# A change to a kernel

A Trainium2 kernel in Tile. Each change is traced through the code before it is run; then its result is given, and at the end why.

## The inputs

From the reference program:

~~~python
D_MODEL = 1024
BATCH = 1
SEQ = 512
DEPTH = 2
EPS = 1e-6
D_FF = 4 * D_MODEL
CONV_CH = D_MODEL // 2
CONV_WIDTH = 31
ATTN_HEAD_DIM = 64
ATTN_HEADS = (D_MODEL // 2) // ATTN_HEAD_DIM
ATTN_WIDTH = ATTN_HEADS * ATTN_HEAD_DIM
MOBA_BLOCK = 256
MOBA_TOP_K = 3
MOBA_Q_CHUNK = 32
AB_IN_WIDTH = 2 * CONV_CH + 3 * ATTN_WIDTH
AB_OUT_WIDTH = CONV_CH + ATTN_WIDTH
LRU_WIDTH = D_MODEL
LRU_HEADS = 8
LRU_BLOCK = LRU_WIDTH // LRU_HEADS
LRU_CONV_WIDTH = 4
LRU_C = 8.0
N_EVEN = (DEPTH + 1) // 2
N_ODD = DEPTH // 2
CHUNK = 64
N_META = 16
ROPE_THETA = 10000.0
A_HEADS = 4
A_DK = 128
A_DV = 128
A_CONV = 4
B_HEADS = 4
B_DH = 128
IDX_HEADS = 8
IDX_DIM = 64
TOPK_MAX = 256
TOPK_DIV = 4
Q_BLOCK = 64
D_FF_2 = 2816
FFN_CONV = 3
A_WIDTH = A_HEADS * A_DV
B_WIDTH = B_HEADS * B_DH
IN_SPLITS = (A_HEADS * A_DK, A_HEADS * A_DK, A_WIDTH, A_WIDTH, A_HEADS, A_HEADS,
             B_WIDTH, B_DH, B_DH, IDX_HEADS * IDX_DIM, IDX_DIM, IDX_HEADS)
IN_COLS = sum(IN_SPLITS)
def setup_inputs(seed=0):
    out = dict(first_inputs(seed))
    for name, value in second_inputs(seed + 1).items():
        if name != "x":
            out[name + "_2"] = value
    return out
def setup_inputs(seed=0):
    import zlib
    import numpy as np
    out = dict(_drawn_inputs(seed))
    spreads = {}
    factors = {'ab_ln_g': 3.021,
     'ab_ln_b': 5.101,
     'c_b_r': 8.0,
     'c_b_i': 8.0,
     'a_out_norm_2': 5.944,
     'q_norm_2': 8.0,
     'k_norm_2': 8.0,
     'kidx_norm_2': 5.868,
     'norm_ffn_2': 2.877}
    for name, (base, spread) in spreads.items():
        noise = np.random.default_rng([zlib.crc32(name.encode()), seed]).standard_normal(out[name].shape)
        drawn = base * np.exp(spread * noise) if base else spread * noise
        out[name] = __import__('jax').numpy.asarray(drawn.astype(out[name].dtype))
    for name, factor in factors.items():
        out[name] = (out[name] * factor).astype(out[name].dtype)
    return out
~~~

## The kernel

This version passes the check below. Parts that the changes do not touch are left out, as marked.

~~~python
import math
from contextlib import ExitStack
import numpy as np
import concourse.bass as bass
import concourse.tile as tile
from concourse import mybir
F32 = mybir.dt.float32
F32R = mybir.dt.float32r
I32 = mybir.dt.int32
AF = mybir.ActivationFunctionType
ALU = mybir.AluOpType
AX = mybir.AxisListType
PSUM = bass.MemoryType.PSUM
P = 128
D = 1024
KB = D // P
S = 512
META = 16
T2 = S + META
EPS = 1e-6
NEG = -1.0e30
SQ2PI = math.sqrt(2.0 / math.pi)
class K:
    def __init__(self, ctx, tc, a):
        self.tc, self.nc, self.a = tc, tc.nc, a
        self.V, self.S, self.G, self.PE = tc.nc.vector, tc.nc.scalar, tc.nc.gpsimd, tc.nc.tensor
        self.cp = ctx.enter_context(tc.tile_pool(name="const", bufs=1))
        self.xp = ctx.enter_context(tc.tile_pool(name="xp", bufs=1))
        self.sp = ctx.enter_context(tc.tile_pool(name="sp", bufs=2))
        self.wp = ctx.enter_context(tc.tile_pool(name="wp", bufs=2))
        self.lo = tc.nc.vector
        self.pending = None
        self.n = 0
    def name(self, s):
        self.n += 1
        return f"{s}_{self.n}"
    def t(self, pool, shape, tag, dt=F32, bufs=None):
        kw = {} if bufs is None else {"bufs": bufs}
        return pool.tile(shape, dt, name=self.name(tag), tag=tag, **kw)
    def setup(self):
        nc, cp = self.nc, self.cp
        self.ident = cp.tile([P, P], F32, name="ident")
        nc.sync.dma_start(self.ident, self.a["c_ident"])
        self.ones = cp.tile([P, P], F32, name="ones")
        self.G.memset(self.ones, 1.0)
    def load_vectors(self, groups):
        nc = self.nc
        self.vec = {}
        for gi, rows in enumerate(groups):
# ... lines 50 to 57 left out
            c = self.cp.tile([P, P], F32, name=f"vcols{gi}")
            self.S.copy(c[:, :n], ps[:, :n])
            for name, ap, cnt in rows:
                self.vec[name] = (c, self.vec[name][1])
    def col(self, name, i):
        c, n = self.vec[name]
        return c[:, n + i:n + i + 1]
    def cols(self, name, i, n):
        c, o = self.vec[name]
        return c[:, o + i:o + i + n]
    def aux(self, tag="a"):
        return self.t(self.pp, [P, 512], tag, bufs=2)
    def weight(self, ap, kb, cols, lo_engine=None):
        raw = self.t(self.wp, [P, KB * P], "wraw", bufs=3)
        hi = self.t(self.wp, [P, KB * P], "whi", F32R)
        lo = self.t(self.wp, [P, KB * P], "wlo", F32R)
        n = kb * cols
        self.nc.sync.dma_start(raw[:, :n].rearrange("p (k c) -> p k c", k=kb),
                               ap.rearrange("(k p) c -> p k c", p=P))
        self.S.copy(hi[:, :n], raw[:, :n])
        (lo_engine or self.lo).tensor_tensor(lo[:, :n], raw[:, :n], hi[:, :n].bitcast(F32), op=ALU.subtract)
        r = lambda x: x[:, :n].rearrange("p (k c) -> p k c", k=kb)
        return r(hi), r(lo)
    def mm(self, T):
        if T == S:
            if self.wide:
                ps = self.t(self.pp, [P, 2, 512], "mm", bufs=2)[:, 0, :]
            else:
                ps = self.t(self.pp, [P, 512], "mm", bufs=2)
            return ps, [(ps, 0, S)], ps
        ps = self.t(self.pp, [P, 2, 512], "mm", bufs=2)
        h = T2 // 2
        return ps[:, :, :h], [(ps[:, 0, :h], 0, h), (ps[:, 1, :h], h, T2)], ps
    def v3(self, x, T):
        return x if T == S else x.rearrange("p (a t) -> p a t", a=2)
    def dense(self, w, parts, T, evac, first=0, order=None):
        kb = len(parts)
        for b in range(w.shape[1] // P):
            view, halves, ps = self.mm(T)
            n = 0
            for k0 in range(0, kb, KB):
                k1 = min(kb, k0 + KB)
                wh, wl = self.weight(w[P * k0:P * k1, P * b:P * b + P], k1 - k0, P)
                for k in order or range(k0, k1):
                    xh, xl = parts[k]
                    for wt, xt in ((wh, xh), (wh, xl), (wl, xh)):
                        for o, t0, t1 in halves:
                            self.PE.matmul(o, lhsT=wt[:, k - k0, :], rhs=xt[:, t0:t1],
                                           start=n == 0, stop=n == 3 * kb - 1)
                        n += 1
            self.flush()
            evac(first + b, view)
    def flush(self):
        if self.pending:
            f, self.pending = self.pending, None
            f()
    def split(self, x, hi, lo, lo_engine=None, hi_engine=None):
        if hi_engine is self.V:
            self.V.tensor_copy(hi, x)
        else:
            self.S.copy(hi, x)
        (lo_engine or self.V).tensor_tensor(lo, x, hi.bitcast(F32), op=ALU.subtract)
    def norm_begin(self, T):
        self.xparts = [(self.t(self.xp, [P, T2], f"xh{k}", F32R)[:, :T],
                        self.t(self.xp, [P, T2], f"xl{k}", F32R)[:, :T]) for k in range(KB)]
        self.sacc = self.t(self.xp, [P, T2], "sacc")[:, :T]
    def norm_block(self, kb, gain, T):
        x = self.x[kb][:, T2 - T:]
        hi, lo = self.xparts[kb]
        self.S.activation(hi, x, AF.Copy, scale=gain)
        self.V.scalar_tensor_tensor(lo, x, gain, hi.bitcast(F32), op0=ALU.mult, op1=ALU.subtract)
        if kb == 0:
            self.S.activation(self.sacc, x, AF.Square)
        else:
            sq = self.t(self.sp, [P, T2], "sq")[:, :T]
            self.S.activation(sq, x, AF.Square)
            (self.V if kb == KB - 1 else self.G).tensor_tensor(self.sacc, self.sacc, sq, op=ALU.add)
    def rsqrt(self, x, shape, tag):
        V = self.V
        y = self.t(self.sp, shape, tag + "y")
        u = self.t(self.sp, shape, tag + "u")
        yi, xi = y.bitcast(I32), x.bitcast(I32)
        V.tensor_scalar(yi, xi, 1, None, op0=ALU.logical_shift_right)
        V.tensor_scalar(yi, yi, -1.0, float(0x5f3759df), op0=ALU.mult, op1=ALU.add)
        for _ in range(3):
            V.tensor_tensor(u, y, y, op=ALU.mult)
            V.scalar_tensor_tensor(u, u, -0.5, x, op0=ALU.mult, op1=ALU.mult)
            V.scalar_tensor_tensor(y, u, 1.5, y, op0=ALU.add, op1=ALU.mult)
        return y
    def tok_tiles(self, T):
        off = T - S
        r = [(i, off + P * i, P) for i in range(S // P)]
        return r + ([(4, 0, META)] if off else [])
    def col_sums(self, acc, T, scale, bias):
        ps = self.aux()
        for i, t0, n in self.tok_tiles(T):
            self.PE.matmul(ps[:n, i:i + 1], lhsT=acc[:, t0:t0 + n], rhs=self.ones[:, 0:1], start=True, stop=True)
        c = self.t(self.sp, [P, 5], "csum")
        if T != S:
            self.G.memset(c, 1.0)
            self.V.tensor_scalar(c[:META, 4:5], ps[:META, 4:5], scale, bias, op0=ALU.mult, op1=ALU.add)
        self.V.tensor_scalar(c[:, :4], ps[:, :4], scale, bias, op0=ALU.mult, op1=ALU.add)
        return c if T != S else c[:, :4]
    def spread(self, r, T, tag):
        dg = self.t(self.sp, [P, 4, P], "diag", bufs=1)
        self.V.tensor_tensor(dg, self.ident[:, None, :].to_broadcast([P, 4, P]),
                             r[:, :4, None].to_broadcast([P, 4, P]), op=ALU.mult)
        ps = self.aux()
        self.PE.matmul(ps, lhsT=self.ones, rhs=dg.rearrange("p a b -> p (a b)"), start=True, stop=True)
        bc = self.t(self.xp, [P, T2], tag)[:, :T]
        self.S.copy(bc[:, T - S:], ps)
        if T != S:
            dm = self.t(self.sp, [META, META], "diagm", bufs=1)
            self.V.tensor_scalar(dm, self.ident[:META, :META], r[:META, 4:5], None, op0=ALU.mult)
            pm = self.aux()
            self.PE.matmul(pm[:, :META], lhsT=self.ones[:META, :], rhs=dm, start=True, stop=True)
            self.S.copy(bc[:, :META], pm[:, :META])
        return bc
    def norm_end(self, T):
        c = self.col_sums(self.sacc, T, 1.0 / D, EPS)
        self.rT = self.rsqrt(c, list(c.shape), "rn")
        self.rbc = self.spread(self.rT, T, "rbc")
    def load_x(self, nxt):
        nc = self.nc
        self.x = [self.t(self.xp, [P, T2], f"x{k}") for k in range(KB)]
        nxt.begin()
        with self.tc.tile_pool(name="xin", bufs=1) as xi:
            xin = [self.t(xi, [P, D], f"xin{i}") for i in range(4)]
            for i in range(4):
                nc.sync.dma_start(xin[i], self.a["x"][0, P * i:P * i + P, :])
            for k in range(KB):
                ps = self.aux()
                for i in range(4):
                    self.PE.transpose(ps[:, P * i:P * i + P], xin[i][:, P * k:P * k + P], self.ident)
                self.V.tensor_copy(self.x[k][:, META:], ps)
                nxt.block(k)
        nxt.end()
    def residual(self, nb, ps, T, half=False):
        x = self.x[nb][:, T2 - T:]
        self.V.scalar_tensor_tensor(self.v3(x, T), ps, 0.5 if half else 1.0, self.v3(x, T), op0=ALU.mult, op1=ALU.add)
    def mixer_ab(self, nxt):
        a, V, S_, G, PE = self.a, self.V, self.S, self.G, self.PE
        w_in, w_out = a["ab_w_in"][0], a["ab_w_out"][0]
        with ExitStack() as es:
            mp = es.enter_context(self.tc.tile_pool(name="ab", bufs=1))
            wk = es.enter_context(self.tc.tile_pool(name="abw", bufs=2))
# ... lines 204 to 213 left out
            def ev_val(b, ps):
                V.tensor_tensor(val[b], ps, self.rbc, op=ALU.mult)
            def ev_gate(b, ps):
                g = self.t(wk, [P, S], "gate")
                V.tensor_tensor(g, ps, self.rbc, op=ALU.mult)
                S_.activation(g, g, AF.Tanh, scale=0.5)
                G.memset(z[b][:, :30], 0.0)
                V.scalar_tensor_tensor(z[b][:, 30:], g, 1.0, val[b], op0=ALU.add, op1=ALU.mult)
            def conv(b):
                cacc[b] = self.t(mp, [P, S], f"val{b}")
                for j in range(31):
                    w = cw[:, j * 4 + b:j * 4 + b + 1]
                    if j == 0:
                        V.tensor_scalar(cacc[b], z[b][:, 0:S], w, None, op0=ALU.mult)
                    else:
                        V.scalar_tensor_tensor(cacc[b], z[b][:, j:j + S], w, cacc[b], op0=ALU.mult, op1=ALU.add)
# ... lines 230 to 235 left out
            def ev_qk(b, ps):
                V.tensor_tensor(qk[b], ps, self.rbc, op=ALU.mult)
            def ev_v(b, ps):
                t = self.t(wk, [P, S], "gate")
                V.tensor_tensor(t, ps, self.rbc, op=ALU.mult)
                pt = self.aux("b")
                for i in range(4):
                    PE.transpose(pt[:, P * i:P * i + P], t[:, P * i:P * i + P], self.ident)
                for i in range(4):
                    S_.copy(vt[i][:, P * b:P * b + P], pt[:, P * i:P * i + P])
            def scores(p, i):
                W = P * (i + 1)
# ... lines 248 to 263 left out
            def values(p, i, s, m):
                W = P * (i + 1)
# ... lines 266 to 323 left out
            def ev(nb, ps):
                self.residual(nb, ps, S)
                nxt.block(nb)
            self.dense(w_out, yp, S, ev, order=[4, 5, 6, 7, 0, 1, 2, 3])
            nxt.end()
    def mlp1(self, l, nxt):
        a, V, S_, G = self.a, self.V, self.S, self.G
        w_up, w_down = a["w_up"][l], a["w_down"][l]
        with ExitStack() as es:
            hp = es.enter_context(self.tc.tile_pool(name="hid", bufs=1))
            wk = es.enter_context(self.tc.tile_pool(name="hidw", bufs=2))
# ... lines 335 to 339 left out
                def up(b, ps):
                    t = self.t(wk, [P, S], "relu")
                    S_.activation(t, ps, AF.Relu)
                    V.tensor_tensor(t, t, t, op=ALU.mult)
                    self.split(t, *hid[b], hi_engine=V)
# ... lines 345 to 349 left out
                def down(nb, ps):
                    t = self.t(wk, [P, S], "down")
                    V.tensor_tensor(t, ps, r2, op=ALU.mult)
                    V.tensor_tensor(self.x[nb][:, META:], self.x[nb][:, META:], t, op=ALU.add)
                    if half:
                        nxt.block(nb)
                self.dense(w_down[2048 * half:2048 * half + 2048, :], hid, S, down)
            nxt.end()
    def mixer_c(self, nxt):
        a, V, S_, G, PE = self.a, self.V, self.S, self.G, self.PE
        w_in, w_out = a["c_w_in"][0], a["c_w_out"][0]
        with ExitStack() as es:
            mp = es.enter_context(self.tc.tile_pool(name="lru", bufs=1))
            wk = es.enter_context(self.tc.tile_pool(name="lruw", bufs=2))
# ... lines 364 to 408 left out
            def ev_g(b, ps):
                g = self.t(wk, [P, S], "gg")
                u = self.t(wk, [P, S], "gu")
                V.tensor_tensor(g, ps, self.rbc, op=ALU.mult)
                S_.activation(u, g, AF.Square)
                V.tensor_scalar(u, u, 0.044715 * SQ2PI, SQ2PI, op0=ALU.mult, op1=ALU.add)
                G.tensor_tensor(u, u, g, op=ALU.mult)
                S_.activation(u, u, AF.Tanh)
                V.scalar_tensor_tensor(g, u, 1.0, g, op0=ALU.add, op1=ALU.mult)
                V.scalar_tensor_tensor(g, g, 0.5, h[b], op0=ALU.mult, op1=ALU.mult)
                yp[b] = (self.t(mp, [P, S], f"wt{b}", F32R), self.t(mp, [P, S], f"yl{b}", F32R))
                self.split(g, *yp[b])
            self.dense(w_in[:, 0:1024], self.xparts, S, ev_g)
            nxt.begin()
            def ev(nb, ps):
                self.residual(nb, ps, S)
                nxt.block(nb)
            self.dense(w_out, yp, S, ev)
            nxt.end()
    def softplus(self, pool, x, sign, shape):
        V, S_ = self.V, self.S
# ... lines 430 to 435 left out
        V.tensor_tensor(e, e, x, op=ALU.min)
        S_.activation(e, e, AF.Exp)
        V.tensor_scalar(u, e, 1.0, None, op0=ALU.add)
        S_.activation(l, u, AF.Ln)
        V.tensor_scalar(d, u, 1.0, None, op0=ALU.subtract)
        V.tensor_scalar(r, d, 0.0, None, op0=ALU.is_equal)
        V.tensor_tensor(l, l, r, op=ALU.add)
        V.tensor_tensor(d, d, r, op=ALU.add)
        V.reciprocal(d, d)
        V.tensor_tensor(l, l, d, op=ALU.mult)
        V.tensor_tensor(l, l, e, op=ALU.mult)
        V.tensor_scalar(r, x, sign, 0.0, op0=ALU.mult, op1=ALU.max)
        V.tensor_tensor(r, r, l, op=ALU.add)
        return r
    def load_meta(self):
        with self.tc.tile_pool(name="meta", bufs=1) as mp:
            m = self.t(mp, [META, D], "meta")
            self.nc.scalar.dma_start(m, self.a["meta_tokens_2"])
            ps = self.aux()
            for k in range(KB):
                self.PE.transpose(ps[:, META * k:META * k + META], m[:, P * k:P * k + P], self.ident[:META, :META])
            for k in range(KB):
                self.S.copy(self.x[k][:, :META], ps[:, META * k:META * k + META])
    def turn_begin(self):
        self.norm_begin(T2)
        self.gg = self.t(self.xp, [P, KB], "gg")
        self.V.tensor_tensor(self.gg, self.cols("final_norm", 0, KB), self.cols("norm_mix", 0, KB), op=ALU.mult)
        self.sacc1 = self.t(self.xp, [P, T2], "sacc1")[:, :S]
    def turn_block(self, kb):
        S_, V, G = self.S, self.V, self.G
# ... lines 466 to 476 left out
        S_.activation(s1, x, AF.Square)
        if kb:
            G.tensor_tensor(self.sacc, self.sacc, sq, op=ALU.add)
            G.tensor_tensor(self.sacc1, self.sacc1, s1, op=ALU.add)
    def turn_end(self):
        V = self.V
        r1 = self.rsqrt(self.col_sums(self.sacc1, S, 1.0 / D, EPS), [P, 4], "rf")
        c = self.col_sums(self.sacc, T2, 1.0 / D, 0.0)
        q = self.t(self.sp, [P, 4], "r1sq")
        V.tensor_tensor(q, r1, r1, op=ALU.mult)
        V.tensor_tensor(c[:, :4], c[:, :4], q, op=ALU.mult)
        V.tensor_scalar(c, c, EPS, None, op0=ALU.add)
        rT = self.rsqrt(c, [P, 5], "rn")
        V.tensor_tensor(rT[:, :4], rT[:, :4], r1, op=ALU.mult)
        self.rT = rT
        self.rbc = self.spread(rT, T2, "rbc")
        f = self.spread(r1, S, "sacc1")
        for k in range(KB):
            x = self.x[k][:, META:]
            V.scalar_tensor_tensor(x, x, self.col("final_norm", k), f, op0=ALU.mult, op1=ALU.mult)
    def rope(self, raw, tab, rot, out, pool):
        h = T2 // 2
        t = self.t(pool, [P, T2], "ac")
        for a in range(2):
            ps = self.aux()
            c = slice(h * a, h * a + h)
            self.PE.matmul(ps[:, :h], lhsT=rot, rhs=raw[:, c], start=True, stop=True)
            self.V.tensor_tensor(t[:, c], ps[:, :h], tab[1][:, c], op=ALU.mult)
        self.G.tensor_tensor(raw, raw, tab[0], op=ALU.mult)
        self.V.tensor_tensor(out, raw, t, op=ALU.add)
    def mixer_2(self, l, nxt):
        a, V, S_, G, PE, nc = self.a, self.V, self.S, self.G, self.PE, self.nc
        w_in = a["w_in_2"][l]
        H4 = range(4)
        tiles = [(4, 0, META)] + [(i, META + P * i, P) for i in range(4)]
        with ExitStack() as es:
            pool = lambda name, bufs=1, e=es: e.enter_context(
                self.tc.tile_pool(name=f"{name}{l}", bufs=bufs, reuse_waits="tile"))
# ... lines 515 to 537 left out
            G.memset(sq5, 1.0)
            def ev_iq(b, ps):
                raw = self.t(wk, [P, 3 + T2], "ax")[:, :T2]
                S_.copy(self.v3(raw, T2), ps)
                self.rope(raw, tabI, self.rotI, iq[b], wk)
            def squares(ps, h, wantp):
                q = self.t(wk, [P, T2], "sqq")
                S_.activation(self.v3(q, T2), ps, AF.Square)
                for i, t0, n in tiles:
                    PE.matmul(wantp[:n, 5 * h + i:5 * h + i + 1], lhsT=q[:, t0:t0 + n], rhs=self.ones[:, 0:1],
                              start=True, stop=True)
            def ev_qk(name, h, out):
                def ev(b, ps):
                    hh = h + b
                    p5 = self.aux("b")
                    squares(ps, 0, p5)
                    V.tensor_copy(sq5[:, hh, :4], p5[:, :4])
                    V.tensor_copy(sq5[:META, hh, 4:5], p5[:META, 4:5])
                    raw = self.t(wk, [P, 3 + T2], "ax")[:, :T2]
                    S_.activation(self.v3(raw, T2), ps, AF.Copy, scale=self.col(name, l))
                    self.rope(raw, tabA, self.rotA, out[b], wk)
                return ev
            def ev_v(b, ps):
                rT = self.rT
                raw = self.t(wk, [P, 3 + T2], "ax")[:, :T2]
                S_.copy(self.v3(raw, T2), ps)
                for i, t0, n in tiles:
                    pv = self.aux("b")
                    PE.transpose(pv[:n, :P], raw[:, t0:t0 + n], self.ident)
                    S_.activation(vt[:n, i, :], pv[:n, :P], AF.Copy, scale=rT[:n, i:i + 1])
            self.dense(w_in[:, 2824:3336], self.xparts, T2, ev_iq)
            xd = self.xd
            for b in range(KB):
                nc.scalar.dma_start(xd[l, b], self.x[b])
            self.dense(w_in[:, 2568:2696], self.xparts, T2, ev_qk("k_norm", 4, [kT]))
            self.dense(w_in[:, 2056:2568], self.xparts, T2, ev_qk("q_norm", 0, qT))
            self.dense(w_in[:, 2696:2824], self.xparts, T2, ev_v)
            raw = self.t(self.wp, [P, KB * P], "wraw", bufs=3)
            hi = self.t(self.wp, [P, KB * P], "whi", F32R)
            lo = self.t(self.wp, [P, KB * P], "wlo", F32R)
            r3 = lambda x: x[:, :640].rearrange("p (k c) -> p k c", k=KB)
# ... lines 579 to 629 left out
            V.scalar_tensor_tensor(iw, st[:, :, 72:80], 512.0 ** -0.5, rT[:, :, None].to_broadcast([P, 5, 8]),
                                   op0=ALU.mult, op1=ALU.mult)
            V.scalar_tensor_tensor(sq5, sq5, 1.0 / P, rr[:, None, :].to_broadcast([P, 5, 5]), op0=ALU.mult, op1=ALU.mult)
            V.tensor_scalar(sq5, sq5, EPS, None, op0=ALU.add)
            f5 = self.rsqrt(sq5, [P, 5, 5], "f5")
            qsc = self.t(sm, [P, 5, 5], "qsc")
            V.tensor_tensor(qsc, f5, rT[:, None, :].to_broadcast([P, 5, 5]), op=ALU.mult)
            kbc = self.spread(qsc[:, 4, :], T2, "sacc")
            V.tensor_tensor(kT, kT, kbc, op=ALU.mult)
            qn = self.t(sm, [P, 5, 4], "qn")
            qp = self.t(sm, [P, 5, 4], "qp")
            V.tensor_scalar(qp, qsc[:, :4, :].rearrange("p h i -> p i h"), P ** -0.5, None, op0=ALU.mult)
            V.tensor_scalar(qn, qp, -1.0, None, op0=ALU.mult)
            score = [None] + [self.t(ap, [P, P * (i + 1)], f"score{i}") for i in range(1, 4)]
            for i in range(1, 4):
                W = P * (i + 1)
                sc = score[i]
# ... lines 647 to 683 left out
            def ev_z(b, ps):
                z = self.t(wk, [P, T2], "ac")
                t = self.t(wk, [P, T2], "sqq")
                V.tensor_tensor(self.v3(z, T2), ps, self.v3(self.rbc, T2), op=ALU.mult)
                S_.activation(t, z, AF.Tanh, scale=0.5)
                V.scalar_tensor_tensor(sz[b], t, 1.0, z, op0=ALU.add, op1=ALU.mult)
# ... lines 690 to 693 left out
            def select(i):
                W = P * (i + 1)
# ... lines 696 to 715 left out
            def attend(i, t0, n):
                W = META if n == META else META + P * (i + 1)
# ... lines 718 to 763 left out
            T = lambda n: self.t(sm, T54, n)
# ... lines 765 to 809 left out
            def hn(x, n):
                return x[:n, :4 * n].rearrange("p (h c) -> p h c", h=4)
            def h128(x, n):
                return x[:n].rearrange("p (h c) -> p h c", h=4)
            def dn_prep(i, t0, n):
# ... lines 815 to 860 left out
                X, XT = d("X"), d("XT")
# ... lines 862 to 900 left out
                for h in H4:
                    PE.matmul(pw[:, h, :], lhsT=kbe[:n, h, :], rhs=XT[:n, h, :n], start=True, stop=True)
                wT = kbe
                S_.copy(wT[:, :, :n], pw)
                prep[i] = (u, wT, qkT)
            state, n_step = [None], [0]
            def dn_step(i, t0, n):
                u, wT, qkT = prep[i]
                d = lambda tag, bufs=None: self.t(dp, [P, 4, P], tag, bufs=bufs)
                b4 = lambda x, m: x[:n, i, :, None].to_broadcast([n, 4, m])
                st_ = state[0]
                xt = lambda b: self.t(self.xp, [P, T2], f"x{b}")[:, :512].rearrange("p (h c) -> p h c", h=4)
                kd, new = xt(4 + n_step[0] % 2), xt(6 + n_step[0] % 2)
                n_step[0] += 1
                pk = h128(self.aux("b"), n)
                for h in H4:
                    PE.transpose(pk[:, h, :], k2[h][:, t0:t0 + n], self.ident)
                for h in H4:
                    S_.activation(kd[:n, h, :], pk[:, h, :], AF.Copy, scale=kd_[:n, i, h:h + 1])
                if st_ is not None:
                    p1 = h128(self.aux(), n)
                    for h in H4:
                        PE.matmul(p1[:, h, :], lhsT=wT[:, h, :n], rhs=st_[:, h, :], start=True, stop=True)
                    V.tensor_tensor(u[:n], u[:n], p1, op=ALU.subtract)
                pS = h128(self.aux(), P)
                for h in H4:
                    PE.matmul(pS[:, h, :], lhsT=kd[:n, h, :], rhs=u[:n, h, :], start=True, stop=True)
                if st_ is None:
                    V.tensor_copy(new, pS)
                else:
                    G.tensor_tensor(new, st_, el[:, i, :, None].to_broadcast([P, 4, P]), op=ALU.mult)
                    V.tensor_tensor(new, new, pS, op=ALU.add)
                state[0] = new
                o = d("ct", 2)
                po = h128(self.aux("b"), n)
                for h in H4:
                    PE.matmul(po[:, h, :], lhsT=qkT[:n, h, :n], rhs=u[:n, h, :], start=True, stop=True)
                if st_ is not None:
                    pa = h128(self.aux("b"), n)
                    for h in H4:
                        PE.matmul(pa[:, h, :], lhsT=q2[h][:, t0:t0 + n], rhs=st_[:, h, :], start=True, stop=True)
                    V.tensor_tensor(o[:n], pa, b4(eg, P), op=ALU.mult)
                    V.tensor_tensor(o[:n], o[:n], po, op=ALU.add)
                else:
                    V.tensor_copy(o[:n], po)
                ss = self.t(wk, [P, 4], "oss")
                sqt = d("dg", 1)
                for h in H4:
                    S_.activation(sqt[:n, h, :], o[:n, h, :], AF.Square, accum_out=ss[:n, h:h + 1])
                c = self.t(wk, [P, 4], "osc")
                V.tensor_tensor(c[:n], ss[:n], s2[:n, i, :], op=ALU.mult)
                V.tensor_scalar(c[:n], c[:n], EPS, None, op0=ALU.add)
                f = self.rsqrt(c[:n], [n, 4], "osr")
                V.tensor_tensor(c[:n], f, sq[:n, i, :], op=ALU.mult)
                V.tensor_tensor(o[:n], o[:n], c[:n, :, None].to_broadcast([n, 4, P]), op=ALU.mult)
                pt = self.aux("b")[:, :4 * n].rearrange("p (h c) -> p h c", h=4)
                for h in H4:
                    PE.transpose(pt[:, h, :], o[:n, h, :], self.ident[:n, :n])
                t = d("t1", 2)
                for h in H4:
                    V.scalar_tensor_tensor(t[:, h, :n], pt[:, h, :], hg, sz[h][:, t0:t0 + n], op0=ALU.mult, op1=ALU.mult)
                for h in H4:
                    hi, lo = oparts[h]
                    S_.copy(hi[:, t0:t0 + n], t[:, h, :n])
                    G.tensor_tensor(lo[:, t0:t0 + n], t[:, h, :n], hi[:, t0:t0 + n].bitcast(F32), op=ALU.subtract)
# ... lines 966 to 968 left out
            def ev_g(b, ps):
                g = self.t(wk, [P, T2], "ac")
                V.tensor_tensor(self.v3(g, T2), ps, self.v3(self.rbc, T2), op=ALU.mult)
                S_.activation(g, g, AF.Tanh, bias=self.bgh[:, 16 * l + b:16 * l + b + 1], scale=0.5)
                nc.scalar.dma_start(gd[l, b], g)
            self.dense(a["w_gate_2"][l], self.xparts, T2, ev_g)
            oparts = [(self.t(self.xp, [P, T2], f"xh{b}", F32R), self.t(self.xp, [P, T2], f"xl{b}", F32R)) for b in range(8)]
            for h in H4:
                self.split(ob[h], *oparts[4 + h])
            for t in tiles:
                dn_step(*t)
            yt = [self.t(mp, [P, T2], n, F32R) for n in [f"qkv{b}" for b in range(12)] + [f"sz{b}" for b in H4]]
            y = list(zip(yt[:8], yt[8:]))
            for b in range(8):
                cs = slice(P * b, P * b + P)
                t = []
                for br, wn in enumerate(("w_branch_a_2", "w_branch_b_2")):
                    wh, wl = self.weight(a[wn][l][:, cs], 4, P)
                    g = self.t(wk, [P, 3 + T2], "ax")[:, :T2]
                    nc.sync.dma_start(g, gd[l, 8 * br + b])
                    view, halves, ps = self.mm(T2)
                    for k in H4:
                        xh, xl = oparts[4 * br + k]
                        for j, (wt, xt) in enumerate(((wh, xh), (wh, xl), (wl, xh))):
                            for o, t0, t1 in halves:
                                PE.matmul(o, lhsT=wt[:, k, :], rhs=xt[:, t0:t1], start=k == 0 and j == 0,
                                          stop=k == 3 and j == 2)
                    V.scalar_tensor_tensor(self.v3(g, T2), self.v3(g, T2), 1.0, view, op0=ALU.add, op1=ALU.mult)
                    t.append(g)
                V.tensor_tensor(t[0], t[0], t[1], op=ALU.add)
                self.split(t[0], *y[b])
            self.x = [self.t(self.xp, [P, T2], f"x{b}") for b in range(KB)]
            for b in range(KB):
                nc.scalar.dma_start(self.x[b], xd[l, b])
            nxt.begin()
            def ev(nb, ps):
                self.residual(nb, ps, T2, half=True)
                nxt.block(nb)
            self.dense(a["w_out_2"][l], y, T2, ev)
            nxt.end()
    def mlp2(self, l, nxt, out=None):
        a, V, S_, G = self.a, self.V, self.S, self.G
        w_up, w_down = a["w_up_2"][l], a["w_down_2"][l]
        F = w_up.shape[1] // 2
        NB = F // P // 2
        with ExitStack() as es:
            hp = es.enter_context(self.tc.tile_pool(name=f"hid2{l}", bufs=1))
            wk = es.enter_context(self.tc.tile_pool(name=f"hid2w{l}", bufs=2))
# ... lines 1017 to 1019 left out
            TD = S if out is not None else T2
# ... lines 1021 to 1036 left out
                def up(b, ps):
                    c = gt[b]
                    V.tensor_tensor(self.v3(c, T2), self.v3(c, T2), ps, op=ALU.mult)
                    self.split(c, *hid[b], hi_engine=V)
# ... lines 1041 to 1050 left out
                def down(nb, ps):
                    t = self.t(wk, [P, T2], "down")[:, T2 - TD:]
                    x = self.x[nb][:, T2 - TD:]
                    V.tensor_tensor(self.v3(t, TD), ps, self.v3(rh[:, T2 - TD:], TD), op=ALU.mult)
                    V.tensor_tensor(x, x, t, op=ALU.add)
                    if half:
                        if out is None:
                            nxt.block(nb)
                        else:
                            out(nb, wk)
# ... lines 1061 to 1064 left out
    def store(self, out):
        def put(nb, pool):
            ps = self.aux()
            for i in range(4):
                self.PE.transpose(ps[:, P * i:P * i + P], self.x[nb][:, META + P * i:META + P * i + P], self.ident)
            o = self.t(pool, [P, 4, P], "outt")
            self.S.copy(o.rearrange("p a b -> p (a b)"), ps)
            self.nc.sync.dma_start(out[0].rearrange("(i p) d -> p i d", p=P)[:, :, P * nb:P * nb + P], o)
        return put
    def fcol(self, l, j, b):
        return self.col(f"conv_ffn{l}", 22 * j + b)
    def setup2(self):
        nc, cp, a = self.nc, self.cp, self.a
        ld = lambda name, shape, src: (lambda t: (nc.scalar.dma_start(t, src), t)[1])(cp.tile(shape, F32, name=name))
        self.rotA = ld("rotA", [P, P], a["c_rot"][0])
        self.rotI = ld("rotI", [P, P], a["c_rot"][1])
        self.triu = ld("triu", [P, P], a["c_mask"][0])
        self.mneg = ld("mneg", [P, P], a["c_mask"][1])
        self.mask0 = ld("mask0", [P, P], a["c_mask"][2])
        self.lmask = ld("lmask", [P, 7, P], a["c_mask"][3:10].rearrange("a p c -> p a c"))
        self.bgh = cp.tile([P, 32], F32, name="bgh")
        self.V.tensor_scalar(self.bgh, self.cols("b_gate", 0, 32), 0.5, None, op0=ALU.mult)
class Norm:
    def __init__(self, k, name, l, T):
        self.k, self.name, self.l, self.T = k, name, l, T
    def begin(self):
        self.k.norm_begin(self.T)
    def block(self, b):
        self.k.norm_block(b, self.k.col(self.name, KB * self.l + b), self.T)
    def end(self):
        self.k.pending = lambda: self.k.norm_end(self.T)
class Turn:
    def __init__(self, k):
        self.k, self.begin, self.block = k, k.turn_begin, k.turn_block
    def end(self):
        self.k.pending = self.k.turn_end
def consts():
    p, c = np.arange(P)[:, None], np.arange(512)[None, :]
    d = (p - (c - 384)).astype(np.float32)
    f4 = np.float32
    def rope(dim):
        inv = f4(1.0) / (f4(10000.0) ** (np.arange(0, dim, 2, dtype=f4) / f4(dim)))
        ang = np.arange(T2, dtype=f4)[:, None] * inv[None, :].astype(f4)
        return np.cos(ang).astype(f4), np.sin(ang).astype(f4)
    ca, sa = rope(128)
    ci, si = rope(64)
    rep = lambda t, n: np.ascontiguousarray(np.concatenate([t.T] * n, 0))
    tok = lambda t: np.stack([t[META + P * i:META + P * i + P] for i in range(4)]
                             + [np.concatenate([t[:META], np.zeros((P - META, 32), f4)])], 1)
    rot = np.zeros((2, P, P), f4)
    for m in range(P):
        k = m + 64 if m < 64 else m - 64
        rot[0, k, m] = -1.0 if m < 64 else 1.0
        k = m + 32 if m % 64 < 32 else m - 32
        rot[1, k, m] = -1.0 if m % 64 < 32 else 1.0
    r, q = np.arange(P)[:, None], np.arange(P)[None, :]
    ms = [r <= q, np.where(r <= q, 0.0, NEG), np.where((r < 64) & (q >= 64), NEG, 0.0)]
    for lev in range(7):
        b = 1 << lev
        ms.append((r // (2 * b) == q // (2 * b)) & ((r // b) % 2 == 0) & ((q // b) % 2 == 1))
    return {"c_ident": np.eye(P, dtype=f4),
            "c_alibi": np.where(d >= 0, -d, f4(NEG)).astype(f4),
            "c_ropeA": np.stack([rep(ca, 2), rep(sa, 2)]),
            "c_ropeI": np.stack([rep(ci, 4), rep(si, 4)]),
            "c_ropeT": np.ascontiguousarray(np.stack([tok(ci), tok(si)], 1)),
            "c_rot": rot,
            "c_mask": np.stack([np.asarray(m, dtype=f4) for m in ms])}
def body(tc, a, out):
    with ExitStack() as ctx:
        k = K(ctx, tc, a)
        dr = ctx.enter_context(tc.tile_pool(name="dr", bufs=1, space=bass.MemoryType.DRAM))
        k.gd = dr.tile([2, 16, P, T2], F32, name="gd")
        k.xd = dr.tile([2, KB, P, T2], F32, name="xd")
# ... lines 1138 to 1140 left out
        with tc.tile_pool(name="ps1", bufs=1, space=PSUM) as k.pp:
# ... lines 1142 to 1160 left out
        with tc.tile_pool(name="ps2", bufs=1, space=PSUM) as k.pp:
# ... lines 1162 to 1166 left out
def kernel(**inputs):
# ... lines 1168 to 1171 left out
    for name, value in {**inputs, **consts()}.items():
        v = np.ascontiguousarray(value)
        arrays["in_" + name] = v
        a[name] = nc.dram_tensor("in_" + name, v.shape, mybir.dt.from_np(v.dtype), kind="ExternalInput").ap()
    out = nc.dram_tensor("out_0", (1, S, D), F32, kind="ExternalOutput").ap()
# ... lines 1177 to 1181 left out
~~~

## The check

Each version is built for the chip and then run in the instruction-level simulator with its race detector on. The run must end, and the outputs must be finite and agree with the reference within bounds. A version can fail by a data race, a semaphore race, a deadlock, NaN or inf, wrong values, a read of memory that it has not written, or a refusal by the build. The simulator fills memory that was never written with NaN and refuses most reads of bytes that still belong to an earlier tile. Tile gives a tile its slot at its first write; tiles of one tag take their slots in the order in which the code first writes them, while other ready work may be reordered; a deadlock over slots is found when the kernel is built. The race detector takes semaphore waits and drains, with what follows from them, as order. Queue order serves between TensorE's matmuls and transposes, except in the row-tile case below; on another engine it does not order a compute instruction's write after an earlier compute instruction's read, whatever the distance. It also counts as data races, when nothing orders them, two engines on one PSUM bank and 32-partition quadrant, reads included; two matmuls from different row tiles of one tiling mode into one bank and quadrant; and two Pool instructions in which different Q7 cores both read or both write the same 16 partitions, the cores being counted from each operand's start partition. A wait on an engine's compute instruction covers its earlier compute instructions. Most reads of SBUF or PSUM bytes last written under another tensor's name are refused, padding included.

## Change 1, to the kernel above

~~~diff
--- before.py
+++ after.py
@@ -29,7 +29,7 @@
         self.sp = ctx.enter_context(tc.tile_pool(name="sp", bufs=2))
         self.wp = ctx.enter_context(tc.tile_pool(name="wp", bufs=2))
         self.lo = tc.nc.vector
-        self.pending = None
+        self.pending, self.held = [], []
         self.n = 0
     def name(self, s):
         self.n += 1
@@ -90,7 +90,7 @@
         return ps[:, :, :h], [(ps[:, 0, :h], 0, h), (ps[:, 1, :h], h, T2)], ps
     def v3(self, x, T):
         return x if T == S else x.rearrange("p (a t) -> p a t", a=2)
-    def dense(self, w, parts, T, evac, first=0, order=None):
+    def dense(self, w, parts, T, evac, first=0, order=None, early=False):
         kb = len(parts)
         for b in range(w.shape[1] // P):
             view, halves, ps = self.mm(T)
@@ -102,15 +102,24 @@
                     xh, xl = parts[k]
                     for wt, xt in ((wh, xh), (wh, xl), (wl, xh)):
                         for o, t0, t1 in halves:
-                            self.PE.matmul(o, lhsT=wt[:, k - k0, :], rhs=xt[:, t0:t1],
-                                           start=n == 0, stop=n == 3 * kb - 1)
+                            ins = self.PE.matmul(o, lhsT=wt[:, k - k0, :], rhs=xt[:, t0:t1],
+                                                 start=n == 0, stop=n == 3 * kb - 1)
                         n += 1
-            self.flush()
-            evac(first + b, view)
-    def flush(self):
+            self.product_done(ins, lambda b=b, view=view: evac(first + b, view), early)
+    def product_done(self, ins, evac, early=False):
+        if early:
+            evac()
+        else:
+            self.held.append(evac)
         if self.pending:
-            f, self.pending = self.pending, None
-            f()
+            with self.tc.issue_after(ins.ins):
+                self.pending.pop(0)()
+        if not self.need_r():
+            held, self.held = self.held, []
+            for f in held:
+                f()
+    def need_r(self):
+        return any(getattr(f, "first", False) for f in self.pending)
     def split(self, x, hi, lo, lo_engine=None, hi_engine=None):
         if hi_engine is self.V:
             self.V.tensor_copy(hi, x)
@@ -158,25 +167,36 @@
             self.V.tensor_scalar(c[:META, 4:5], ps[:META, 4:5], scale, bias, op0=ALU.mult, op1=ALU.add)
         self.V.tensor_scalar(c[:, :4], ps[:, :4], scale, bias, op0=ALU.mult, op1=ALU.add)
         return c if T != S else c[:, :4]
-    def spread(self, r, T, tag):
+    def diag(self, r, T):
         dg = self.t(self.sp, [P, 4, P], "diag", bufs=1)
         self.V.tensor_tensor(dg, self.ident[:, None, :].to_broadcast([P, 4, P]),
                              r[:, :4, None].to_broadcast([P, 4, P]), op=ALU.mult)
+        if T == S:
+            return dg, None
+        dm = self.t(self.sp, [META, META], "diagm", bufs=1)
+        self.V.tensor_scalar(dm, self.ident[:META, :META], r[:META, 4:5], None, op0=ALU.mult)
+        return dg, dm
+    def spread(self, dg, T, tag):
+        dg, dm = dg
         ps = self.aux()
         self.PE.matmul(ps, lhsT=self.ones, rhs=dg.rearrange("p a b -> p (a b)"), start=True, stop=True)
         bc = self.t(self.xp, [P, T2], tag)[:, :T]
         self.S.copy(bc[:, T - S:], ps)
         if T != S:
-            dm = self.t(self.sp, [META, META], "diagm", bufs=1)
-            self.V.tensor_scalar(dm, self.ident[:META, :META], r[:META, 4:5], None, op0=ALU.mult)
             pm = self.aux()
             self.PE.matmul(pm[:, :META], lhsT=self.ones[:META, :], rhs=dm, start=True, stop=True)
             self.S.copy(bc[:, :META], pm[:, :META])
         return bc
     def norm_end(self, T):
-        c = self.col_sums(self.sacc, T, 1.0 / D, EPS)
-        self.rT = self.rsqrt(c, list(c.shape), "rn")
-        self.rbc = self.spread(self.rT, T, "rbc")
+        v = {}
+        def sums():
+            c = self.col_sums(self.sacc, T, 1.0 / D, EPS)
+            self.rT = self.rsqrt(c, list(c.shape), "rn")
+            v["d"] = self.diag(self.rT, T)
+        def bc():
+            self.rbc = self.spread(v["d"], T, "rbc")
+        sums.first = bc.first = True
+        self.pending = [sums, bc]
     def load_x(self, nxt):
         nc = self.nc
         self.x = [self.t(self.xp, [P, T2], f"x{k}") for k in range(KB)]
@@ -480,20 +500,26 @@
             G.tensor_tensor(self.sacc1, self.sacc1, s1, op=ALU.add)
     def turn_end(self):
         V = self.V
-        r1 = self.rsqrt(self.col_sums(self.sacc1, S, 1.0 / D, EPS), [P, 4], "rf")
-        c = self.col_sums(self.sacc, T2, 1.0 / D, 0.0)
-        q = self.t(self.sp, [P, 4], "r1sq")
-        V.tensor_tensor(q, r1, r1, op=ALU.mult)
-        V.tensor_tensor(c[:, :4], c[:, :4], q, op=ALU.mult)
-        V.tensor_scalar(c, c, EPS, None, op0=ALU.add)
-        rT = self.rsqrt(c, [P, 5], "rn")
-        V.tensor_tensor(rT[:, :4], rT[:, :4], r1, op=ALU.mult)
-        self.rT = rT
-        self.rbc = self.spread(rT, T2, "rbc")
-        f = self.spread(r1, S, "sacc1")
-        for k in range(KB):
-            x = self.x[k][:, META:]
-            V.scalar_tensor_tensor(x, x, self.col("final_norm", k), f, op0=ALU.mult, op1=ALU.mult)
+        v = {}
+        def sums():
+            c1 = self.col_sums(self.sacc1, S, 1.0 / D, EPS)
+            c = self.col_sums(self.sacc, T2, 1.0 / D, 0.0)
+            V.scalar_tensor_tensor(c[:, :4], c1, EPS, c[:, :4], op0=ALU.mult, op1=ALU.add)
+            V.tensor_scalar(c[:, 4:5], c[:, 4:5], EPS, None, op0=ALU.add)
+            self.rT = self.rsqrt(c, [P, 5], "rn")
+            v["c1"] = c1
+            v["d"] = self.diag(self.rT, T2)
+        def bc():
+            self.rbc = self.spread(v["d"], T2, "rbc")
+            v["d1"] = self.diag(self.rsqrt(v["c1"], [P, 4], "rf"), S)
+        def bc1():
+            v["f"] = self.spread(v["d1"], S, "sacc1")
+        def final(k):
+            for k in (k, k + 1):
+                x = self.x[k][:, META:]
+                V.scalar_tensor_tensor(x, x, self.col("final_norm", k), v["f"], op0=ALU.mult, op1=ALU.mult)
+        sums.first = bc.first = True
+        self.pending = [sums, bc, bc1] + [lambda k=k: final(k) for k in range(0, KB, 2)]
     def rope(self, raw, tab, rot, out, pool):
         h = T2 // 2
         t = self.t(pool, [P, T2], "ac")
@@ -565,10 +591,8 @@
                     pv = self.aux("b")
                     PE.transpose(pv[:n, :P], raw[:, t0:t0 + n], self.ident)
                     S_.activation(vt[:n, i, :], pv[:n, :P], AF.Copy, scale=rT[:n, i:i + 1])
-            self.dense(w_in[:, 2824:3336], self.xparts, T2, ev_iq)
+            self.dense(w_in[:, 2824:3336], self.xparts, T2, ev_iq, early=True)
             xd = self.xd
-            for b in range(KB):
-                nc.scalar.dma_start(xd[l, b], self.x[b])
             self.dense(w_in[:, 2568:2696], self.xparts, T2, ev_qk("k_norm", 4, [kT]))
             self.dense(w_in[:, 2056:2568], self.xparts, T2, ev_qk("q_norm", 0, qT))
             self.dense(w_in[:, 2696:2824], self.xparts, T2, ev_v)
@@ -634,12 +658,15 @@
             f5 = self.rsqrt(sq5, [P, 5, 5], "f5")
             qsc = self.t(sm, [P, 5, 5], "qsc")
             V.tensor_tensor(qsc, f5, rT[:, None, :].to_broadcast([P, 5, 5]), op=ALU.mult)
-            kbc = self.spread(qsc[:, 4, :], T2, "sacc")
+            kbc = self.spread(self.diag(qsc[:, 4, :], T2), T2, "sacc")
             V.tensor_tensor(kT, kT, kbc, op=ALU.mult)
             qn = self.t(sm, [P, 5, 4], "qn")
             qp = self.t(sm, [P, 5, 4], "qp")
             V.tensor_scalar(qp, qsc[:, :4, :].rearrange("p h i -> p i h"), P ** -0.5, None, op0=ALU.mult)
             V.tensor_scalar(qn, qp, -1.0, None, op0=ALU.mult)
+            assert not self.pending
+            for b in range(KB):
+                nc.scalar.dma_start(xd[l, b], self.x[b])
             score = [None] + [self.t(ap, [P, P * (i + 1)], f"score{i}") for i in range(1, 4)]
             for i in range(1, 4):
                 W = P * (i + 1)
@@ -903,43 +930,48 @@
                 wT = kbe
                 S_.copy(wT[:, :, :n], pw)
                 prep[i] = (u, wT, qkT)
-            state, n_step = [None], [0]
+            xt = lambda b: self.t(self.xp, [P, T2], f"x{b}")[:, :512].rearrange("p (h c) -> p h c", h=4)
+            state = [None]
+            kds = {}
+            def dn_keys(i, t0, n):
+                kd = xt(4 + (i + 1) % 5 % 2)
+                pk = h128(self.aux("b"), n)
+                for h in H4:
+                    PE.transpose(pk[:, h, :], k2[h][:, t0:t0 + n], self.ident)
+                for h in H4:
+                    S_.activation(kd[:n, h, :], pk[:, h, :], AF.Copy, scale=kd_[:n, i, h:h + 1])
+                kds[i] = kd
             def dn_step(i, t0, n):
                 u, wT, qkT = prep[i]
-                d = lambda tag, bufs=None: self.t(dp, [P, 4, P], tag, bufs=bufs)
-                b4 = lambda x, m: x[:n, i, :, None].to_broadcast([n, 4, m])
-                st_ = state[0]
-                xt = lambda b: self.t(self.xp, [P, T2], f"x{b}")[:, :512].rearrange("p (h c) -> p h c", h=4)
-                kd, new = xt(4 + n_step[0] % 2), xt(6 + n_step[0] % 2)
-                n_step[0] += 1
-                pk = h128(self.aux("b"), n)
-                for h in H4:
-                    PE.transpose(pk[:, h, :], k2[h][:, t0:t0 + n], self.ident)
-                for h in H4:
-                    S_.activation(kd[:n, h, :], pk[:, h, :], AF.Copy, scale=kd_[:n, i, h:h + 1])
+                st_, new = state[0], xt(6 + (i + 1) % 5 % 2)
                 if st_ is not None:
                     p1 = h128(self.aux(), n)
                     for h in H4:
                         PE.matmul(p1[:, h, :], lhsT=wT[:, h, :n], rhs=st_[:, h, :], start=True, stop=True)
                     V.tensor_tensor(u[:n], u[:n], p1, op=ALU.subtract)
+                    G.tensor_tensor(new, st_, el[:, i, :, None].to_broadcast([P, 4, P]), op=ALU.mult)
                 pS = h128(self.aux(), P)
                 for h in H4:
-                    PE.matmul(pS[:, h, :], lhsT=kd[:n, h, :], rhs=u[:n, h, :], start=True, stop=True)
+                    PE.matmul(pS[:, h, :], lhsT=kds[i][:n, h, :], rhs=u[:n, h, :], start=True, stop=True)
                 if st_ is None:
                     V.tensor_copy(new, pS)
                 else:
-                    G.tensor_tensor(new, st_, el[:, i, :, None].to_broadcast([P, 4, P]), op=ALU.mult)
                     V.tensor_tensor(new, new, pS, op=ALU.add)
                 state[0] = new
+                return u, st_
+            def dn_out(i, t0, n, u, st_):
+                qkT = prep[i][2]
+                d = lambda tag, bufs=None: self.t(dp, [P, 4, P], tag, bufs=bufs)
                 o = d("ct", 2)
-                po = h128(self.aux("b"), n)
-                for h in H4:
-                    PE.matmul(po[:, h, :], lhsT=qkT[:n, h, :n], rhs=u[:n, h, :], start=True, stop=True)
                 if st_ is not None:
                     pa = h128(self.aux("b"), n)
                     for h in H4:
                         PE.matmul(pa[:, h, :], lhsT=q2[h][:, t0:t0 + n], rhs=st_[:, h, :], start=True, stop=True)
-                    V.tensor_tensor(o[:n], pa, b4(eg, P), op=ALU.mult)
+                    V.tensor_tensor(o[:n], pa, eg[:n, i, :, None].to_broadcast([n, 4, P]), op=ALU.mult)
+                po = h128(self.aux("b"), n)
+                for h in H4:
+                    PE.matmul(po[:, h, :], lhsT=qkT[:n, h, :n], rhs=u[:n, h, :], start=True, stop=True)
+                if st_ is not None:
                     V.tensor_tensor(o[:n], o[:n], po, op=ALU.add)
                 else:
                     V.tensor_copy(o[:n], po)
@@ -953,10 +985,12 @@
                 f = self.rsqrt(c[:n], [n, 4], "osr")
                 V.tensor_tensor(c[:n], f, sq[:n, i, :], op=ALU.mult)
                 V.tensor_tensor(o[:n], o[:n], c[:n, :, None].to_broadcast([n, 4, P]), op=ALU.mult)
+                return o
+            def dn_store(i, t0, n, o):
                 pt = self.aux("b")[:, :4 * n].rearrange("p (h c) -> p h c", h=4)
                 for h in H4:
                     PE.transpose(pt[:, h, :], o[:n, h, :], self.ident[:n, :n])
-                t = d("t1", 2)
+                t = self.t(dp, [P, 4, P], "t1", bufs=2)
                 for h in H4:
                     V.scalar_tensor_tensor(t[:, h, :n], pt[:, h, :], hg, sz[h][:, t0:t0 + n], op0=ALU.mult, op1=ALU.mult)
                 for h in H4:
@@ -975,28 +1009,44 @@
             oparts = [(self.t(self.xp, [P, T2], f"xh{b}", F32R), self.t(self.xp, [P, T2], f"xl{b}", F32R)) for b in range(8)]
             for h in H4:
                 self.split(ob[h], *oparts[4 + h])
-            for t in tiles:
-                dn_step(*t)
-            yt = [self.t(mp, [P, T2], n, F32R) for n in [f"qkv{b}" for b in range(12)] + [f"sz{b}" for b in H4]]
-            y = list(zip(yt[:8], yt[8:]))
-            for b in range(8):
-                cs = slice(P * b, P * b + P)
-                t = []
-                for br, wn in enumerate(("w_branch_a_2", "w_branch_b_2")):
-                    wh, wl = self.weight(a[wn][l][:, cs], 4, P)
-                    g = self.t(wk, [P, 3 + T2], "ax")[:, :T2]
-                    nc.sync.dma_start(g, gd[l, 8 * br + b])
-                    view, halves, ps = self.mm(T2)
-                    for k in H4:
-                        xh, xl = oparts[4 * br + k]
-                        for j, (wt, xt) in enumerate(((wh, xh), (wh, xl), (wl, xh))):
-                            for o, t0, t1 in halves:
-                                PE.matmul(o, lhsT=wt[:, k, :], rhs=xt[:, t0:t1], start=k == 0 and j == 0,
-                                          stop=k == 3 and j == 2)
-                    V.scalar_tensor_tensor(self.v3(g, T2), self.v3(g, T2), 1.0, view, op0=ALU.add, op1=ALU.mult)
-                    t.append(g)
-                V.tensor_tensor(t[0], t[0], t[1], op=ALU.add)
-                self.split(t[0], *y[b])
+            dn_keys(*tiles[0])
+            outs = []
+            for n, t in enumerate(tiles):
+                if n < 4:
+                    dn_keys(*tiles[n + 1])
+                us = dn_step(*t)
+                if len(outs) == 2:
+                    dn_store(*outs.pop(0))
+                outs.append((*t, dn_out(*t, *us)))
+            for o in outs:
+                dn_store(*o)
+            def branch(br, b):
+                wn = ("w_branch_a_2", "w_branch_b_2")[br]
+                wh, wl = self.weight(a[wn][l][:, P * b:P * b + P], 4, P)
+                g = self.t(wk, [P, 3 + T2], "ax")[:, :T2]
+                nc.sync.dma_start(g, gd[l, 8 * br + b])
+                view, halves, ps = self.mm(T2)
+                for k in H4:
+                    xh, xl = oparts[4 * br + k]
+                    for j, (wt, xt) in enumerate(((wh, xh), (wh, xl), (wl, xh))):
+                        for o, t0, t1 in halves:
+                            PE.matmul(o, lhsT=wt[:, k, :], rhs=xt[:, t0:t1], start=k == 0 and j == 0,
+                                      stop=k == 3 and j == 2)
+                return g, view
+            tb = []
+            for b in range(KB):
+                g, ps = branch(1, b)
+                t = self.t(mp, [P, T2], f"qkv{4 + b}")
+                V.scalar_tensor_tensor(self.v3(t, T2), self.v3(g, T2), 1.0, ps, op0=ALU.add, op1=ALU.mult)
+                tb.append(t)
+            y = []
+            hi_tags = [f"qkv{b}" for b in H4] + [f"sz{b}" for b in H4]
+            for b in range(KB):
+                g, ps = branch(0, b)
+                V.scalar_tensor_tensor(self.v3(g, T2), self.v3(g, T2), 1.0, ps, op0=ALU.add, op1=ALU.mult)
+                V.tensor_tensor(g, g, tb[b], op=ALU.add)
+                y.append((self.t(mp, [P, T2], hi_tags[b], F32R), self.t(mp, [P, T2], f"qkv{4 + b}", F32R)))
+                self.split(g, *y[b])
             self.x = [self.t(self.xp, [P, T2], f"x{b}") for b in range(KB)]
             for b in range(KB):
                 nc.scalar.dma_start(self.x[b], xd[l, b])
@@ -1092,12 +1142,12 @@
     def block(self, b):
         self.k.norm_block(b, self.k.col(self.name, KB * self.l + b), self.T)
     def end(self):
-        self.k.pending = lambda: self.k.norm_end(self.T)
+        self.k.norm_end(self.T)
 class Turn:
     def __init__(self, k):
         self.k, self.begin, self.block = k, k.turn_begin, k.turn_block
     def end(self):
-        self.k.pending = self.k.turn_end
+        self.k.turn_end()
 def consts():
     p, c = np.arange(P)[:, None], np.arange(512)[None, :]
     d = (p - (c - 384)).astype(np.float32)
~~~

### Trace

1. The diff in order.
 - `__init__`: `pending` becomes a list, and `held` is new.
 - `dense`: keeps the last matmul as `ins` and calls `product_done`. `flush` goes and `need_r` comes. PSUM tag "mm" (2 slots) is affected.
 - `spread` is split into `diag` (tags "diag", "diagm", one slot each) and `spread`.
 - `norm_end` and `turn_end` become lists of pieces. Tag "r1sq" goes. "csum", "rfy", "rny", "rbc" and "sacc1" stay.
 - `mixer_2`: iq is evacuated early, the `xd` stores move behind `qn`, and `kbc` goes through `diag`.
 - The delta step is cut into `dn_keys`, `dn_step`, `dn_out` and `dn_store` (tags x4 to x7, "ct", "t1", PSUM "a" and "b").
 - The branch products run all of b first, then all of a, with `tb` in qkv4 to qkv11.
 - `Norm.end` and `Turn.end` call directly.

2. Can held evacuations exhaust "mm"? With a Norm, `pending = [sums, bc]`. Product 0 takes slot 0, `held` has 1, `sums` is popped, and `need_r` is true because of `bc`. Product 1 takes slot 1, `held` has 2, `bc` is popped, `need_r` is false, and both evacuations run. Product 2 needs slot 0, whose reader is traced by then and needs only `rbc`, from a matmul into tag "a". Two slots are enough. From there each evacuation runs at its own product. `lambda b=b, view=view` binds the right block.

3. Does a held evacuation meet values that exist? `ev_val` reads `self.rbc` at call time, after `bc` assigned it. The visible first group of `mixer_2` is iq, with `early=True`. `ev_iq` names `tabI`, `rotI` and `iq`, with neither `rbc` nor `rT`, so its early call is sound. The first groups of `mixer_c`, `mlp1` and `mlp2` are left out, so a read there between product 0 and product 1 cannot be examined.

4. `issue_after(ins.ins)` puts NoSync edges from the piece's TensorE instructions to the product's last matmul. Those instructions are traced later than `ins`, and `ins` depends on none of them. The edges point backwards only and form no cycle. Pieces with only VectorE work, such as `final`, get none.

5. Is the pending list empty at the assert? After Turn there are 3 + 4 = 7 pieces. iq has 512/128 = 4 products: `sums`, `bc`, `bc1`, `final(0)`. The key group has 1: `final(2)`. The query group has 4: `final(4)`, `final(6)`, then nothing. The `ev_v` group has 1. The list is empty after product 7 of 10. With Norm it is empty after 2. `rT` is set at product 0, before `ev_v` reads it.

6. Turn's arithmetic. Before: c = m·r1² + EPS, with rT = c^(-1/2)·r1, which is (m + EPS/r1²)^(-1/2). Since c1 = mean + EPS = 1/r1², the new `c1·EPS + c` is the same quantity. Column 4 gets + EPS as before, and its rows past META hold 1.0 from the memset. Shapes are [P,4] against [P,4]. All operands are in SBUF on VectorE, at partition 0.

7. Turn's slots. "csum" has two: c1 and c. c1 is read in `bc`, and no third "csum" is written in between. "diag" has one: `d` is written in `sums` and read by the matmul in `bc`. `d1` is written after that matmul in the text and read in `bc1`. Between the pieces only `ev_iq` runs, which takes no "diag". "sacc1": `f` takes the slot after c1's column sums read the accumulator, and `final` reads it up to the query group. The later `kbc` takes "sacc" and "diag" after all of that. In `final`, the tuple `(k, k + 1)` is evaluated before `k` is rebound, so pairs 0,1 to 6,7 are covered once each.

8. The `xd` stores must carry the scaled x. They stand after the assert, so all eight `final` writes precede them, and Tile orders each DMA after its writer. x4 to x7 are first retaken in visible code by `dn_keys` and `dn_step`, later than the stores. Whether the left-out lines between the value group and `iw` take an x tag is not visible. The reload into new `x` tiles comes after the stores in the text.

9. Delta keys by hand. The tiles have i = 4, 0, 1, 2, 3, so `(i + 1) % 5` is 0, 1, 2, 3, 4. kd tags: x4, x5, x4, x5, x4. In trip 0, kd0 exists already and kd1 is written in x5. In trip 2, `dn_keys` for 3 writes x5, whose previous holder kd1 was last read by pS in trip 1. In trip 4 no key is made and kd4 in x4 is read. kd0 has only 16 rows written, and the read is `[:n]` with n = 16.

10. States: new tags x6, x7, x6, x7, x6. Would trip 2's early `G.tensor_tensor(new, ...)` overwrite a state still needed by `dn_out`? x6 held state 0, read by `dn_step` 1 and by `dn_out` 1 through `pa`. The release covers `dn_out` 1, which is traced in trip 1, before `dn_step` 2. The Pool operation reads x7 and `el`, both SBUF, and VectorE then adds pS. At trip 0 `st_` is None, VectorE copies pS, and `dn_out` copies po.

11. "ct" has two slots. Trips 0 and 1 fill both. In trip 2 `len(outs) == 2`, `dn_store` reads o0, then `dn_out` writes o2 into its slot. Trips 3 and 4 repeat this, and the last two are stored after the loop. Had the store come after `dn_out`, three would be live; here it comes before. PSUM "b": pk, pa, po and pt each have a traced reader before the slot is asked for again. pa is now read before po is written, which suits two slots. pS, p1 and others live in separate tiles, thus separate banks.

12. u is changed in `dn_step` and read in `dn_out` after it; `prep` itself is unchanged. `eg[:n, i, :, None]` equals the former `b4(eg, P)`. `t1` keeps its tag and count. `d` is defined in `dn_out`, where "ct" and "dg" use it.

13. Branches. `branch(1, b)` reads oparts 4 to 7, written by `split(ob[h], ...)`. tb[b] goes to qkv4 to qkv11, retaken after every traced `dn` reader of k2 and v2. In the second loop `y[b]` low takes qkv{4+b}, the slot of tb[b]. Its first write is the subtraction in `split`, after `V.tensor_tensor(g, g, tb[b], ...)` read it; no cycle. High tags are qkv0 to 3 and sz0 to 3, sixteen tiles in all as before, and sz was last read in `dn_store`. "ax" holds one live g per call, within two slots. The sum is a + b, as before.

14. Space: no tag grows and "r1sq" disappears. Callers of `flush` or of the old `spread` in left-out lines cannot be seen.

15. Weighing: no visible fault remains. The riskiest new access is the Pool write of `new` into the slot of the state two steps back, closed by `outs.append((*t, dn_out(*t, *us)))` in the trip before. Next is the delayed `xd` store, closed in visible code by `assert not self.pending` and by x4 to x7 being retaken later. The forecast is a pass, with a small remainder for the unseen lines.

Verdict before the run: it passes the check (chance of passing: 85 in 100).

### Result

The version passed the check.

## Why change 1 passed

A near version deadlocked:

~~~text
DeadlockException: Deadlock detected!
Tile csum_4036_24828 (needed by I-24829, InstMemset from kernel.py::166) is waiting for a slot of tag 'csum' of pool 'sp' (bufs=2); all of that tag's slots are held by csum_2559_14459, csum_2983_18621.
Tile ax_2378_13330 (needed by I-13331, InstDMACopy from kernel.py::1027) is waiting for a slot of tag 'ax' of pool 'm2w0' (bufs=2); all of that tag's slots are held by ax_2366_13260, ax_2372_13295.
Tile x6_2305_12940 (needed by I-12947, InstTensorTensor from kernel.py::952) is waiting for a slot of tag 'x6' of pool 'xp' (bufs=1); all of that tag's slots are held by x6_2294_12892.
[cut]
~~~

From that version to this one:

~~~diff
--- before.py
+++ after.py
@@ -935,5 +935,5 @@
             kds = {}
             def dn_keys(i, t0, n):
-                kd = xt(4 + i % 2)
+                kd = xt(4 + (i + 1) % 5 % 2)
                 pk = h128(self.aux("b"), n)
                 for h in H4:
@@ -944,5 +944,5 @@
             def dn_step(i, t0, n):
                 u, wT, qkT = prep[i]
-                st_, new = state[0], xt(6 + i % 2)
+                st_, new = state[0], xt(6 + (i + 1) % 5 % 2)
                 if st_ is not None:
                     p1 = h128(self.aux(), n)
~~~

The riskiest point is the pair of states in `dn_step`. The old state `st_` and the new one are both live when `G.tensor_tensor(new, st_, ...)` makes the first write of `new`. Each tag x6 and x7 has one slot in pool `xp`, so the two states must carry different tags at every step.

The tiles run in the order i = 4, 0, 1, 2, 3. `xt(6 + (i + 1) % 5 % 2)` turns that into x6, x7, x6, x7, x6, so neighbours never match. The slot retaken two steps later belonged to a state whose last readers, in the `dn_step` and `dn_out` of the trip between, are already traced.

The near version used `xt(6 + i % 2)`, which gives x6, x6, x7, x6, x7. At the second tile the Pool multiply reads the state in x6 and is the first write of another x6 tile. That write needs the slot released, and the release waits for the same multiply. The message shows it: tile `x6_2305_12940`, needed by I-12947, an InstTensorTensor, waits while `x6_2294_12892` holds the slot. The `ax` and `csum` waits are likely knock-on effects. The deciding rules are that a tile gets its slot at its first write and that a release depends on all accessors. Tile found the cycle at build time, so nothing reached a chip.

The trace in hindsight. The forecast was right. Step 10 decided it by listing the state tags as x6, x7, x6, x7, x6. It asked only about reuse two steps back, though, and step 15 credited the `outs.append` line for that. It did not say that `st_` and `new` must differ within one step, which is where the near version broke.

Step 7 is false in "Between the pieces only `ev_iq` runs". Pieces are popped at products 0 to 6, and `ev_qk` evacuations run after products 4 and 5, before `final(6)`. They take no "diag", so its conclusion stands.

Steps 3, 8 and 14 rested partly on left-out lines: first-group readers, x tags before `iw`, and unseen callers. The pass settles these for this checker only; chip behaviour is not run.

To carry over. When a recurrence alternates between single-slot tags by tile index, write the tags out in the real iteration order, here 4, 0, 1, 2, 3. Check that no instruction reads the old tile while making the first write of a new tile with the same tag.
